# A change to a kernel

A Trainium2 kernel in Tile. Each change is traced through the code before it is run; then its result is given, and at the end why.

## The inputs

From the reference program:

~~~python
D_MODEL = 1024
BATCH = 1
SEQ = 256
DEPTH = 2
CHUNK = 64
Q_BLOCK = 128
PLE_DIM = 256
MLA_HEADS = 4
MLA_NOPE = 64
MLA_ROPE = 32
MLA_V = 64
MLA_Q_RANK = 192
MLA_KV_RANK = 128
ROPE_THETA = 10000.0
DIFF_HEADS = 4
DIFF_QK = 64
DIFF_V = 2 * DIFF_QK
SB_HEADS = 4
SB_D = 64
REL_BUCKETS = 32
REL_MAX_DIST = 128
N_EXPERTS = 16
N_GROUPS = 4
EXPERTS_PER_GROUP = N_EXPERTS // N_GROUPS
TOP_K = 2
D_EXPERT = 512
MLA_IN = MLA_Q_RANK + MLA_KV_RANK + MLA_ROPE
DIFF_IN = 2 * DIFF_HEADS * 2 * DIFF_QK + DIFF_HEADS * DIFF_V
SB_IN = 3 * SB_HEADS * SB_D
D_IN = MLA_IN + DIFF_IN + SB_IN
D_MIX = MLA_HEADS * MLA_V + DIFF_HEADS * DIFF_V + SB_HEADS * SB_D
DEEPNORM_ALPHA = (2 * DEPTH) ** 0.25
DEEPNORM_BETA = (8 * DEPTH) ** -0.25
EPS = 1e-5
NEG_INF = -1e30
GLA_HEADS = 4
GLA_DK = 128
GLA_DV = 128
GLA_QK = GLA_HEADS * GLA_DK
GLA_V = GLA_HEADS * GLA_DV
GLA_GATE_RANK = 16
GLA_GATE_NORM = 16.0
GLA_CHUNK = 64
GMLP_GROUPS = 4
GMLP_GROUP_CH = 128
GMLP_CHUNK = 128
MOBA_HEADS = 4
def setup_inputs(seed=0):
    out = dict(first_inputs(seed))
    for name, value in second_inputs(seed + 1).items():
        if name != "x":
            out[name + "_2"] = value
    return out
def setup_inputs(seed=0):
    import zlib
    import numpy as np
    out = dict(_drawn_inputs(seed))
    spreads = {}
    factors = {'mla_q_norm': 8.0,
     'mla_kv_norm': 4.767,
     'w_gate_up_2': 2.763,
     'b_gate_2': 7.772,
     'gla_norm_w_2': 27.333,
     'gmlp_ln_g_2': 51.629,
     'gmlp_ln_b_2': 48.596,
     'gmlp_b_s_2': 2.992}
    for name, (base, spread) in spreads.items():
        noise = np.random.default_rng([zlib.crc32(name.encode()), seed]).standard_normal(out[name].shape)
        drawn = base * np.exp(spread * noise) if base else spread * noise
        out[name] = __import__('jax').numpy.asarray(drawn.astype(out[name].dtype))
    for name, factor in factors.items():
        out[name] = (out[name] * factor).astype(out[name].dtype)
    return out
~~~

## The kernel

This version passes the check below. Parts that the changes do not touch are left out, as marked.

~~~python
import math
from contextlib import ExitStack
import numpy as np
import concourse.bass as bass
import concourse.tile as tile
from concourse import mybir
F32 = mybir.dt.float32
F32R = mybir.dt.float32r
BF16 = mybir.dt.bfloat16
I32 = mybir.dt.int32
AF = mybir.ActivationFunctionType
OP = mybir.AluOpType
# ... lines 13 to 15 left out
D = 1024
KD = 8
NE = 16
# ... lines 19 to 23 left out
O2 = dict(gq=0, gk=512, gv=1024, gg=1536, glr=2048, gu=2064, gvv=2576, mq=3088, mk=3600, mv=4112, gl=4624)
# ... lines 25 to 28 left out
def t5_thresholds():
    import jax
    import jax.numpy as jnp
# ... lines 32 to 37 left out
def level_order():
    tau = t5_thresholds()
    order, theta = [15], [-1e9]
    for j in range(14, -1, -1):
        order.append(j)
        theta.append(float(-tau[j] + 1))
    for j in range(1, 16):
        order.append(16 + j)
        theta.append(float(tau[j - 1]))
# ... lines 47 to 50 left out
def make_consts():
    cols = []
    def put(name, a):
        a = np.asarray(a, np.float32).reshape(128, -1)
        CONST_COLS[name] = (sum(c.shape[1] for c in cols), a.shape[1])
        cols.append(a)
# ... lines 57 to 75 left out
    half = np.arange(16, dtype=np.float32)
# ... lines 77 to 82 left out
    return np.ascontiguousarray(np.concatenate(cols, 1))
def tiled(w, cols):
    k = w.shape[0] // 128
    parts = [np.ascontiguousarray(w[:, a:b].reshape(k, 128, b - a).transpose(1, 0, 2)).reshape(-1) for a, b in cols]
    return np.concatenate(parts)
N2 = [(0, 512), (512, 1024)]
def prep(inp):
    g = {k: np.asarray(v) for k, v in inp.items()}
# ... lines 91 to 101 left out
    a["w_gate"] = np.concatenate([tiled(g["w_gate"][l, e], [(0, 512)]) for l in range(L) for e in range(NE)])
    a["w_up"] = np.concatenate([tiled(g["w_up"][l, e], [(0, 512)]) for l in range(L) for e in range(NE)])
    a["w_down"] = np.concatenate([tiled(g["w_down"][l, e], N2) for l in range(L) for e in range(NE)])
    a["ple_proj"] = np.concatenate([tiled(g["ple_proj"][l], N2) for l in range(L)])
    a["ple_gate"] = np.concatenate([tiled(g["ple_gate"][l], N2) for l in range(L)])
    a["w_in2"] = np.concatenate([tiled(g["w_in_2"][l], [(o, o + n) for _, o, n in W2_ORDER]) for l in range(L)])
# ... lines 108 to 114 left out
    a["rb"] = g["router_b"].reshape(1, 16)
    a["wgu"] = np.concatenate([g["w_gate_up_2"], g["b_gate_2"][:, None, :]], 1)
    a["wsT"] = g["gmlp_w_s_2"].transpose(0, 3, 1, 2)
    order, _ = level_order()
    rel = g["rel_bias"]
    a["lev"] = np.stack([rel[np.asarray(order)], rel[np.asarray([order[0]] + order[:-1])]])
    cols = []
    for l in range(L):
        qn = np.pad(g["mla_q_norm"][l], (0, 64)).reshape(2, 128).T
        cols += [qn, g["mla_kv_norm"][l][:, None], g["diff_subln"][l][:, None], g["gla_norm_w_2"][l][:, None],
                 g["gmlp_b_s_2"][l].T]
    a["pcol"] = np.concatenate(cols, 1)
    a["lnp"] = np.stack([np.stack([np.concatenate([g[f"ln{i}_{c}" + s][l] for c in "gb"]) for l in range(L) for i in (1, 2)])
                         for s in ("", "_2")]).reshape(8, 2048)
    a["gln"] = np.stack([np.concatenate([g["gmlp_ln_g_2"][l], g["gmlp_ln_b_2"][l]]) for l in range(L)])
    a["lam"] = np.stack([np.concatenate([g["diff_lambda_" + n][l] for n in ("q1", "k1", "q2", "k2")]) for l in range(L)])
    a["const"] = make_consts()
    return {k: np.ascontiguousarray(v) for k, v in a.items()}
PC = dict(qn=0, kvn=2, subln=3, gnw=4, bs=5)
PCW = 9
def bcast_rows(ap, n=128):
    return bass.AP(tensor=ap.tensor, offset=ap.offset, ap=[[0, n]] + [list(q) for q in ap.ap[1:]])
import bisect
def np_rearrange(m, pattern, **sizes):
    left, right = (s.strip() for s in pattern.split("->"))
    def groups(s):
        out, cur = [], None
        for tok in s.replace("(", " ( ").replace(")", " ) ").split():
            if tok == "(":
                cur = []
            elif tok == ")":
                out.append(cur)
                cur = None
            elif cur is not None:
# ... lines 149 to 152 left out
    gl, gr = groups(left), groups(right)
    size, full = dict(sizes), []
    for g, n in zip(gl, m.shape):
        known = 1
        free = None
# ... lines 158 to 162 left out
        if free is not None:
            size[free] = n // known
        full += [(a, size[a]) for a in g]
    names = [a for a, _ in full]
    v = m.reshape([n for _, n in full]).transpose([names.index(a) for g in gr for a in g])
    return v.reshape([int(np.prod([size[a] for a in g])) for g in gr])
_MIRROR = {}
SB, PS, DR = 0, 1, 2
class VT:
    count = 0
    def __init__(self, rec, pool, space, shape, dtype, name, tag, bufs, cls=None):
        self.cls = cls
        self.rec, self.pool, self.space, self.shape, self.dtype = rec, pool, space, tuple(shape), dtype
        self.name, self.tag, self.bufs, self.real = name, tag, bufs, None
        self.key = (id(pool), tag or name)
        self.left = 0
        self.free = 0.0
        self.acc = []
        rec.bufs[self.key] = bufs
        if self.shape not in _MIRROR:
            _MIRROR[self.shape] = np.arange(int(np.prod(shape)), dtype=np.int32).reshape(shape)
        self.width = int(np.prod(shape[1:]))
    def get(self):
        if self.real is None:
            kw = dict(tag=self.tag, bufs=self.bufs) if self.tag else {}
            self.real = self.pool.tile(list(self.shape), self.dtype, name=self.name, **kw)
        return self.real
class V:
    __slots__ = ("t", "m", "chain", "dtype")
    def __init__(self, t, m, chain, dtype):
        self.t, self.m, self.chain, self.dtype = t, m, chain, dtype
# ... lines 194 to 196 left out
    def __getitem__(self, k):
        return V(self.t, self.m[k], self.chain + (("i", k),), self.dtype)
    def rearrange(self, pat, **kw):
        return V(self.t, np_rearrange(self.m, pat, **kw), self.chain + (("r", (pat, kw)),), self.dtype)
    def to_broadcast(self, shape):
        return V(self.t, np.broadcast_to(self.m, shape), self.chain + (("b", shape),), self.dtype)
    def bitcast(self, dt):
        return V(self.t, self.m, self.chain + (("c", dt),), dt)
    def real(self):
        a = self.t.get()
        for k, v in self.chain:
# ... lines 208 to 211 left out
            elif k == "b":
                a = a.to_broadcast(list(v))
# ... lines 214 to 216 left out
    def region(self):
# ... lines 218 to 220 left out
        w = t.width
        z = (0,) * (self.m.ndim - 1)
        p0, p1 = int(self.m[(0,) + z]) // w, int(self.m[(-1,) + z]) // w + 1
        g = max(1, (w + 63) // 64)
        b = np.zeros(w // g + 1, np.uint8)
# ... lines 226 to 232 stand in the diff
        self.rec, self.name = rec, name
    def __getattr__(self, fn):
        return lambda *a, **k: self.rec.add(self.name, fn, a, k)
class Pool:
    def __init__(self, rec, real, space, bufs):
        self.rec, self.real, self.space, self.bufs = rec, real, space, bufs
    def tile(self, shape, dtype, name, tag=None, bufs=None, cls=None):
        t = VT(self.rec, self.real, self.space, shape, dtype, name, tag, bufs or self.bufs, cls)
        return V(t, _MIRROR[t.shape], (), dtype)
QUOTA = {"dense": 4}
ENGINES = ("tensor", "vector", "scalar", "gpsimd", "sync")
TICK = 10240 / 3
# ... lines 245 to 251 stand in the diff
        if self.sink is not None:
# ... lines 253 to 259 stand in the diff
        ins = [a for a in list(args[1:]) + [v for k, v in kw.items() if k not in ("out", "accum_out")] if isinstance(a, V)]
        outs = [a for a in outs if isinstance(a, V)]
# ... lines 262 to 268 stand in the diff
        for views, w in ((ins, False), (outs, True)):
            for v in views:
                t = v.t
                if t not in o.tiles:
                    o.tiles.append(t)
                r = v.region()
                for q, r2, w2 in t.acc:
                    if (w or w2) and q is not o and r[0] < r2[1] and r2[0] < r[1] and r[2] & r2[2]:
                        deps.add(q.i)
                if w:
                    t.acc = [x for x in t.acc if not (r[0] <= x[1][0] and x[1][1] <= r[1] and not (x[1][2] & ~r[2]))]
                t.acc.append((o, r, w))
        o.deps = deps
# ... lines 282 to 301 stand in the diff
        for o in ops:
            o.wait = len(o.deps)
            for d in o.deps:
                users[d].append(o)
        slots = {k: [0.0] * n for k, n in self.bufs.items()}
        count = {k: np.zeros(len(ops) + 1, np.int32) for k in self.bufs}
        last = {}
        for o in ops:
            for t in o.new:
                t.first = o.i
            for t in o.tiles:
# ... lines 313 to 345 stand in the diff
                    if t.cls and live.get(t.cls, 0) >= QUOTA[t.cls]:
                        return None
                    if count[t.key][front:t.first].max() >= self.bufs[t.key]:
                        return None
                f = slots[t.key]
# ... lines 351 to 366 stand in the diff
                if best is None or c < best[1] - slack:
                    best = (o, c, s)
                if c <= now + 1:
                    break
            return best
        while len(seq) < len(ops):
            best = None
            for e, lst in ready.items():
                if not lst:
                    continue
                if e not in best_of:
                    best_of[e] = pick(e)
                c = best_of[e]
                if c is not None and (best is None or c[1] < best[1]):
                    best = c
            if best is None:
                stuck = [(o.i, o.eng, o.fn, o.src, [(t.name, t.tag, len(slots[t.key])) for t in o.new]) for l in ready.values() for o in l][:20]
                raise RuntimeError(f"no order found at {len(seq)} of {len(ops)}: {stuck}")
# ... lines 385 to 391 stand in the diff
                    if t.cls:
                        live[t.cls] = live.get(t.cls, 0) + 1
                    if t.first > front:
                        count[t.key][front:t.first] += 1
                    best_of.clear()
            dur = o.dur
            if o.eng == "tensor":
                tick = int(s / TICK)
                if cols.get(tick - 1, 0.0) < 3060:
                    dur = 2 * o.dur
                cols[tick] = cols.get(tick, 0.0) + o.cols
            elif o.table and table not in o.table:
# ... lines 404 to 412 stand in the diff
            if o.nbytes:
                dma = max(dma, end + 1200.0) + o.nbytes / 345.0
                end = dma + 900.0
            o.end, o.s = end, s
            seq.append(o)
            done[o.i] = True
            if o.i == front:
                front += int(np.argmin(done[front:]))
                best_of.clear()
            for t in o.tiles:
                t.left -= 1
                t.free = max(t.free, end)
                if not t.left:
                    bisect.insort(slots[t.key], t.free + 60.0)
                    if t.cls:
                        live[t.cls] -= 1
                    best_of.clear()
            for u in users[o.i]:
                if o.nbytes:
                    r = end + 100.0
                elif u.eng != o.eng:
                    r = end + o.lat
                elif o.eng in ("vector", "scalar", "gpsimd"):
                    r = end + 130.0
                else:
                    r = end
                rtime[u.i] = max(rtime[u.i], r)
# ... lines 440 to 452 stand in the diff
        x = self.call(o.eng, o.fn, o.args, o.kw)
        DUMP.append((x.ins.name if hasattr(x, 'ins') else str(x), o.s, o.dur, o.eng, o.fn, o.i, o.src))
    def call(self, eng, fn, args, kw):
        r = lambda a: a.real() if isinstance(a, V) else a
        return getattr(getattr(self.tc.nc, eng), fn)(*[r(a) for a in args], **{k: r(v) for k, v in kw.items()})
    def run(self):
        import time
        t0 = time.time()
        seq = self.order()
        print('order', time.time() - t0, len(seq), self.span)
        with self.tc.manual_schedule():
            for o in seq:
                if o.fn == "if":
                    n = self.tc.nc.values_load(o.args[0].real(), min_val=0, max_val=S)
                    with self.tc.If(n > o.args[1]):
                        for c in o.body:
                            self.call(*c)
                else:
                    self.issue(o)
SLACK = {"vector": 150.0, "scalar": 150.0}
def cost(o, ins, outs):
    o.nbytes, o.cols, o.table = 0, 0.0, ()
    size = lambda v: v.m.size // v.m.shape[0]
    n = size(outs[0]) if outs else 1
    psum = any(v.t.space == PS for v in ins + outs)
    if o.fn == "dma_start":
        o.nbytes = (outs[0] if outs else ins[0]).m.size * 4
        return {"sync": 450.0, "scalar": 60.0}.get(o.eng, 1000.0), 0.0
    if o.eng == "tensor":
        if o.fn == "transpose":
            k = ins[0].shape[0]
            o.cols = 4.0 * k if False else 2.0 * k
            return 109.0 if k > 64 else 80.0, 200.0
        lhsT = o.args[1]
        m, rows = lhsT.shape[1], lhsT.shape[0] / 128
        if lhsT.dtype == F32R:
            d = max(0.4222 * n, 107.0 if m > 64 else 54.0)
        elif lhsT.dtype == BF16:
# ... lines 491 to 493 left out
        o.cols = d * 2.4 * rows
        return d, 200.0
    if o.eng == "scalar":
        if o.fn == "activation":
            o.table = TABLES.get(o.args[2].name if len(o.args) > 2 else o.kw["func"].name, ())
        d = 0.84 * n + (75.0 if psum else 95.0)
        return d + (93.0 if "accum_out" in o.kw else 0.0), 210.0
    if o.eng == "vector":
        two = o.fn in ("tensor_tensor", "tensor_add", "tensor_sub", "tensor_mul", "scalar_tensor_tensor", "bn_stats", "tensor_reduce",
                       "reciprocal")
        if o.fn in ("tensor_reduce", "bn_stats", "bn_aggr"):
            n = size(ins[0])
        if o.fn == "reciprocal":
# ... lines 507 to 510 left out
def trace_src():
    import sys
    f, out = sys._getframe(3), []
    while f is not None and len(out) < 3 and f.f_code.co_name != "build":
# ... lines 515 to 517 left out
class XT:
    def __init__(self, hi, lo):
        self.hi, self.lo = hi, lo
class HV:
    def __init__(self, f, k):
        self.f, self.k = f, k
    def __getitem__(self, key):
        _, h, n = key
        return self.f[h // 2].rearrange("p (h n) -> p h n", n=256)[0:self.k, h % 2, n]
class Model:
    def __init__(self, tc, A, ctx):
        self.nc, self.A = Recorder(tc), A
        def pool(n, kind=SB, **k):
            return Pool(self.nc, ctx.enter_context(tc.tile_pool(name=n, bufs=1, **k)), kind, 1)
        self.cp = pool("const")
        self.ring = pool("ring")
        self.acts = pool("acts")
        self.small = pool("small")
        self.work = pool("work")
# ... lines 537 to 539 left out
    def nm(self, s):
        self.n += 1
        return f"{s}_{self.n}"
    def ps(self, name="ps", cls=None):
        return self.pp.tile([128, 512], F32, name=self.nm(name), tag="ps", bufs=8, cls=cls)
    def t2k(self, name, dt=F32, bufs=21):
        return self.work.tile([128, 512], dt, name=self.nm(name), tag="t2k", bufs=bufs)
    def sm(self, cols, name="sm", dt=F32):
        assert cols <= 64
        if cols > 16:
            return self.small.tile([128, cols], dt, name=self.nm(name), tag="sm64", bufs=6)
        return self.small.tile([128, cols], dt, name=self.nm(name), tag="sm", bufs=40)
    def x4(self, name, shape=(128, 4, 256)):
        return self.acts.tile(list(shape), F32R, name=self.nm(name), tag="x4", bufs=12)
    def xT(self, name, nt=2):
        return XT([self.x4(name) for _ in range(nt)], [self.x4(name) for _ in range(nt)])
    def htile(self, name):
        return self.acts.tile([128, 2, 1024], F32, name=self.nm(name), tag="h", bufs=2)
    def wblock(self, ap, off, kt, nb):
        nc = self.nc
        out = []
        step = min(kt, 1024 // nb)
        for c in range(0, kt, step):
            kk = min(step, kt - c)
            raw = self.ring.tile([128, 1024], F32, name=self.nm("raw"), tag="raw", bufs=5)
            hi = self.ring.tile([128, 1024], F32R, name=self.nm("whi"), tag="whi", bufs=6)
            lo = self.ring.tile([128, 1024], F32R, name=self.nm("wlo"), tag="wlo", bufs=6)
            w = kk * nb
            nc.sync.dma_start(raw[:, :w], bass.AP(tensor=ap.tensor, offset=ap.offset + off + c * nb,
                                                  ap=[[kt * nb, 128], [1, w]]))
            nc.scalar.copy(hi[:, :w], raw[:, :w])
            nc.vector.tensor_sub(lo[:, :w], raw[:, :w], hi[:, :w])
            out.append((hi[:, :w].rearrange("p (k n) -> p k n", n=nb), lo[:, :w].rearrange("p (k n) -> p k n", n=nb), c, kk))
        return out
    def mm_ops(self, x, w):
        ops = []
        for hi, lo, c, kk in w:
            for j in range(kk):
                k = c + j
                ops += [(x.hi[k // 4][:, k % 4], hi[:, j]), (x.lo[k // 4][:, k % 4], hi[:, j])]
            for j in range(kk):
                k = c + j
                ops += [(x.hi[k // 4][:, k % 4], lo[:, j])]
        return ops
    def mm_tok(self, ps, x, w, t, nb, start=True, stop=True):
        ops = self.mm_ops(x, w)
        for i, (xx, ww) in enumerate(ops):
            self.nc.tensor.matmul(ps[:, :nb], xx[:, t * 128:(t + 1) * 128], ww[:, :nb],
                                  start=start and i == 0, stop=stop and i == len(ops) - 1)
    def mm_feat(self, out, x, w, c0, m):
        ops = self.mm_ops(x, w)
        for i, (xx, ww) in enumerate(ops):
            self.nc.tensor.matmul(out, ww[:, c0:c0 + m], xx, start=(i == 0), stop=(i == len(ops) - 1))
    def split_ps(self, hi, lo, ps, scale=None):
        nc = self.nc
        if scale is None:
            nc.scalar.copy(hi, ps)
            nc.vector.tensor_sub(lo, ps, hi)
# ... lines 598 to 624 stand in the diff
        return t
    def layernorm(self, acc, resid, lnp, hnew, x, t, alpha=ALPHA):
        nc = self.nc
        tt = [self.t2k("lnt") for _ in range(2)]
        st = self.sm(12, "st")
        for n in range(2):
            sl = slice(n * 512, n * 512 + 512)
            nc.vector.scalar_tensor_tensor(tt[n], resid[:, t, sl], alpha, acc[n], op0=OP.mult, op1=OP.add)
            nc.vector.bn_stats(st[:, n * 6:n * 6 + 6], tt[n])
        mv = self.sm(2, "mv")
        nc.vector.bn_aggr(mv, st.rearrange("p (a b) -> p a b", b=6))
        rs = self.rsqrt(mv[:, 1:2], 1e-5, 1)
        for n in range(2):
# ... lines 638 to 640 left out
            nc.vector.scalar_tensor_tensor(hnew[:, t, sl], tt[n], rs, lnp[:, 1024 + n * 512:1536 + n * 512],
                                           op0=OP.mult, op1=OP.add)
            if x is not None:
                self.feat(hnew[:, t, sl], x, n, t)
    def setup(self):
        nc, A = self.nc, self.A
# ... lines 647 to 649 left out
        self.c = {k: ct[:, o:o + n] for k, (o, n) in CONST_COLS.items()}
# ... lines 651 to 663 left out
        pos = self.cp.tile([128, 2, 2], I32, name="pos")
# ... lines 665 to 672 left out
        ki = self.sm(64, "ki", I32)
# ... lines 674 to 676 left out
        c1 = float(np.float32(6.28125))
        rest = 2 * math.pi - c1
        c2 = float((np.array([rest], np.float32).view(np.uint32) & np.uint32(0xFFFFF000)).view(np.float32)[0])
        c3 = float(np.float32(rest - c2))
        r = ang
        for cc in (c1, c2, c3):
            r2 = self.sm(64, "rr")
            nc.vector.scalar_tensor_tensor(r2, kf, -cc, r, op0=OP.mult, op1=OP.add)
            r = r2
        PI, TP, LIM = math.pi, 2 * math.pi, 3.1415925
        def wrap(v):
            for cmp, sgn, lim in ((OP.is_gt, -TP, PI), (OP.is_lt, TP, -PI)):
# ... lines 689 to 698 left out
        nc.vector.tensor_scalar(rc, r, PI / 2, None, op0=OP.add)
# ... lines 700 to 707 left out
    def load_x(self):
        nc, A = self.nc, self.A
        x = self.xT("x")
        for i in range(2):
            raw = self.ring.tile([128, 4, 256], F32, name=self.nm("raw"), tag="raw", bufs=5)
            nc.sync.dma_start(raw, A["xT"][:, 4 * i:4 * i + 4])
            nc.scalar.copy(x.hi[i], raw)
            nc.vector.tensor_sub(x.lo[i], raw, x.hi[i])
# ... lines 716 to 718 left out
    def rope(self, dst, src, kind, t, heads):
# ... lines 720 to 722 left out
        s4 = src.rearrange("p h (a b) -> p h a b", a=2)
        a = self.work.tile([128, heads, 2, 16], F32, name=self.nm("ropa"), tag="rop", bufs=6)
        b = self.work.tile([128, heads, 2, 16], F32, name=self.nm("ropb"), tag="rop", bufs=6)
# ... lines 726 to 729 left out
    def attn(self, q, k, scale, mask):
# ... lines 731 to 743 left out
        mx, sm, nm = self.sm(8, "mx"), self.sm(8, "sum"), self.sm(8, "nm")
# ... lines 745 to 747 left out
        nc.vector.tensor_scalar(nm, mx, -scale, None, op0=OP.mult)
# ... lines 749 to 777 left out
        ps = self.ps("pT")
# ... lines 779 to 788 left out
    def feat(self, src, x, n, t, scale=None):
# ... lines 790 to 795 left out
    def setup1(self):
        nc, A = self.nc, self.A
# ... lines 798 to 847 left out
        self.rb = self.cp.tile([128, 16], F32, name="rb")
# ... lines 849 to 863 left out
    def mixers1(self, l, x):
        nc, A = self.nc, self.A
# ... lines 866 to 954 left out
        mx, sm = self.sm(16, "dmx"), self.sm(16, "dsm")
        nm = self.sm(16, "dnm")
# ... lines 957 to 1007 left out
        for t in range(2):
# ... lines 1009 to 1030 left out
            for i in range(2):
                pv = pt.rearrange("p (a b) -> p a b", b=128)[:, 2 * i:2 * i + 2]
                ks = slice(2, 4) if i == 0 else slice(0, 2)
                self.split_ps(mixT.hi[i][:, ks, tsl], mixT.lo[i][:, ks, tsl], pv, sl1)
        w = wb(3)
        sq_, sk_ = self.t2k("sbq"), self.t2k("sbk")
        for i, (a, sc) in enumerate(((sq_, 0.125), (sk_, 1.0))):
# ... lines 1038 to 1051 left out
        for par in range(2):
# ... lines 1053 to 1057 left out
            for j in range(2):
                o = zA[par][:, j * 256:(j + 1) * 256]
                b = zB[par][:, j * 128:(j + 1) * 128]
                kk, qq = sk_[r, j * 256:(j + 1) * 256], sq_[r, j * 256:(j + 1) * 256]
                nc.tensor.matmul(o, kk[:, 0:128], qq, start=False, stop=True, skip_group_check=True)
                nc.tensor.matmul(b, kk[:, 128:256], qq[:, 128:256], start=False, stop=True, skip_group_check=True)
        zs = [(zB[0], 256), (zB[1], 256), (zA[0], 512), (zA[1], 512)]
        sp = []
        for z, n in zs:
# ... lines 1067 to 1071 left out
            nc.vector.scalar_tensor_tensor(e, z, 0.0, e, op0=OP.max, op1=OP.add)
# ... lines 1073 to 1087 left out
        self.split_ps(mixT.hi[1][:, 2:4], mixT.lo[1][:, 2:4], p.rearrange("p (a b) -> p a b", b=256))
        return mixT
    def wo_ln(self, l, h, mixT, keep_tok=True):
        nc, A = self.nc, self.A
        lnp = self.load_lnp(2 * l)
        ww = [self.wblock(A["w_o"], l * D * D + n * D * 512, 8, 512) for n in range(2)]
        hn = self.htile("h1")
        x1 = self.xT("x1")
        acc = {}
        for n in range(2):
            for t in range(2):
                acc[n, t] = self.ps("wo", "dense")
                self.mm_tok(acc[n, t], mixT, ww[n], t, 512)
        for t in range(2):
            self.layernorm([acc[0, t], acc[1, t]], h, lnp, hn, x1, t)
        return hn, x1
    def route(self, x):
        nc = self.nc
        lg = self.sm(32, "lg")
        for t in range(2):
            p = self.ps("router")
            ts = slice(t * 128, t * 128 + 128)
            for k in range(8):
                nc.tensor.matmul(p[:, 0:32], x.hi[k // 4][:, k % 4, ts], self.rw[:, k, :], start=k == 0, stop=True,
                                 skip_group_check=True)
                nc.tensor.matmul(p[:, 0:16], x.lo[k // 4][:, k % 4, ts], self.rw[:, k, 0:16], start=False, stop=True,
# ... lines 1114 to 1118 left out
        nc.vector.tensor_scalar(sc, sc, 0.5, 0.5, op0=OP.mult, op1=OP.add)
        sel = self.sm(32, "sel")
        nc.vector.tensor_tensor(sel.rearrange("p (t e) -> p t e", e=16), sc.rearrange("p (t e) -> p t e", e=16),
                                self.rb[:, None, :].to_broadcast([128, 2, 16]), op=OP.add)
# ... lines 1123 to 1135 left out
        nc.vector.scalar_tensor_tensor(s2, f1, -1e9, sel, op0=OP.mult, op1=OP.add)
# ... lines 1137 to 1147 left out
        gate, den = self.sm(32, "gate"), self.sm(2, "den")
        nc.vector.tensor_mul(gate, sc, pick)
        g3 = gate.rearrange("p (t e) -> p t e", e=16)
        nc.vector.tensor_reduce(den, g3, axis=AX.X, op=OP.add)
# ... lines 1152 to 1156 left out
        nc.tensor.matmul(p[:, 16:32], self.c["sut"], pick[:, 16:32], start=False, stop=True)
        nc.tensor.matmul(p[:, 32:48], self.c["ones"], pick[:, 0:16], start=True, stop=False)
        nc.tensor.matmul(p[:, 32:48], self.c["ones"], pick[:, 16:32], start=False, stop=True)
        slot = self.sm(32, "slot")
        nc.vector.scalar_tensor_tensor(slot, p[:, 0:32], 1.0, pick, op0=OP.add, op1=OP.mult)
        most = self.small.tile([128, 1], I32, name=self.nm("most"), tag="most", bufs=2)
        nc.vector.tensor_reduce(most, p[:, 32:48], axis=AX.X, op=OP.max)
        return gate, slot, most
    def moe_rest(self, l, x, gate, slot, r, cap):
        nc, A = self.nc, self.A
        gr = self.sm(32, "grest")
        nc.vector.scalar_tensor_tensor(gr, slot, float(cap), gate, op0=OP.is_gt, op1=OP.mult)
        for e in range(NE):
            wg = self.wblock(A["w_gate"], (l * NE + e) * D * 512, 8, 512)
            sg = []
            for t in range(2):
                p = self.ps("rg", "dense")
                self.mm_tok(p, x, wg, t, 512)
                a = self.t2k("rg")
                nc.scalar.activation(a, p, AF.Silu)
                sg.append(a)
            wu = self.wblock(A["w_up"], (l * NE + e) * D * 512, 8, 512)
            hT = []
            for t in range(2):
                hT.append(XT(*([self.t2k("rh", F32R).rearrange("p (k t) -> p k t", t=128)] for _ in range(2))))
                p = self.ps("ru", "dense")
                self.mm_tok(p, x, wu, t, 512)
                nc.vector.scalar_tensor_tensor(sg[t], p, gr[:, t * 16 + e:t * 16 + e + 1], sg[t], op0=OP.mult, op1=OP.mult)
                self.feat(sg[t], hT[t], 0, 0)
            for n in range(2):
                wd = self.wblock(A["w_down"], ((l * NE + e) * 2 + n) * 512 * 512, 4, 512)
                for t in range(2):
                    p = self.ps("ry", "dense")
                    self.mm_tok(p, hT[t], wd, 0, 512)
                    sl = slice(n * 512, n * 512 + 512)
                    nc.vector.scalar_tensor_tensor(r[:, t, sl], p, 2.0, r[:, t, sl], op0=OP.mult, op1=OP.add)
    def ple(self, l, x, r):
        nc, A = self.nc, self.A
        ph, pl = (self.t2k(n, F32R).rearrange("p (k t) -> p k t", k=2) for n in ("pTh", "pTl"))
        raw = self.ring.tile([128, 2, 256], F32, name=self.nm("raw"), tag="raw", bufs=5)
        nc.sync.dma_start(raw, A["pT"][l])
        nc.scalar.copy(ph, raw)
        nc.vector.tensor_sub(pl, raw, ph)
        px = XT([ph], [pl])
        for n in range(2):
            w = self.wblock(A["ple_gate"], l * D * D + n * D * 512, 8, 512)
# ... lines 1203 to 1209 left out
            w = self.wblock(A["ple_proj"], l * 256 * D + n * 256 * 512, 2, 512)
            for t in range(2):
                p = self.ps("pp", "dense")
                self.mm_tok(p, px, w, t, 512)
                nc.vector.scalar_tensor_tensor(th[t], th[t], 1.0, p, op0=OP.add, op1=OP.mult)
                sl = slice(n * 512, n * 512 + 512)
                nc.vector.tensor_add(r[:, t, sl], r[:, t, sl], th[t])
    def moe(self, l, h, x, cap=CAP):
        nc, A = self.nc, self.A
        ht = XT([self.x4("hth", (128, 1024)) for _ in range(2)], [self.x4("htl", (128, 1024)) for _ in range(2)])
        for t in range(2):
            nc.scalar.copy(ht.hi[t], h[:, t])
            nc.vector.tensor_sub(ht.lo[t], h[:, t], ht.hi[t])
        gate, slot, most = self.route(x)
# ... lines 1224 to 1230 stand in the diff
        nc.vector.tensor_copy(g2[:, :, 0], gate)
        nc.vector.tensor_sub(g2[:, :, 1], gate, g2[:, :, 0])
        XG, OH = {}, {}
        def onehot(g):
            OH[g] = [self.t2k("oh", F32R).rearrange("p (e s) -> p e s", s=128) for _ in range(2)]
            for t in range(2):
                s = slot[:, t * 16 + g * 4:t * 16 + g * 4 + 4, None].to_broadcast([128, 4, 128])
                nc.vector.tensor_tensor(OH[g][t], s, self.c["iota"][:, None, :].to_broadcast([128, 4, 128]), op=OP.is_equal)
        def gather(g):
            onehot(g)
            XG[g] = [self.x4("xg", (128, 2, 4, 128)) for _ in range(4)]
            for k in range(8):
                p = self.ps("xg")
                for i, src in enumerate((ht.hi, ht.lo)):
                    for t in range(2):
                        nc.tensor.matmul(p[:, i * 256:(i + 1) * 256], src[t][:, k * 128:(k + 1) * 128],
                                         OH[g][t][:, :, 0:64], start=t == 0, stop=t == 1)
                o = XG[g][k // 2][:, k % 2].rearrange("p e (i s) -> p i e s", i=2)
                i = p.rearrange("p (i e s) -> p i e s", i=2, e=4)
                if k % 2:
                    nc.scalar.copy(o, i)
                else:
                    nc.vector.tensor_copy(o, i)
# ... lines 1254 to 1259 stand in the diff
            xg = XG[e // 4]
            p = self.ps("st")
            for t in range(2):
                nc.tensor.transpose(p[:, t * 128:(t + 1) * 128], OH[e // 4][t][:, e % 4].bitcast(F32), self.ident)
            for t in range(2):
                nc.tensor.matmul(p[:, 256:258], OH[e // 4][t][:, e % 4], g2[:, t * 16 + e, :], start=t == 0, stop=t == 1)
            st = self.t2k("st", F32R)[:, 0:256]
            nc.scalar.copy(st, p[:, 0:256])
            gw = self.sm(1, "gw")
            nc.vector.tensor_reduce(gw, p[:, 256:258], axis=AX.X, op=OP.add)
            gu = []
            for i, name in enumerate(("w_gate", "w_up")):
                w = self.wblock(A[name], (l * NE + e) * D * 512, 8, 512)
                p = self.ps("gu", "dense")
                ops = [(c + j, part[:, j]) for hi, lo, c, kk in w for part in (hi, lo) for j in range(kk)]
                for q, (k, ww) in enumerate(ops):
                    nc.tensor.matmul(p, xg[k // 2][:, k % 2, e % 4, :], ww, start=q == 0, stop=q == len(ops) - 1)
# ... lines 1277 to 1286 left out
                                     start=True, stop=True)
            sg, hid = self.t2k("sg")[:, 0:256], self.t2k("hid")[:, 0:256]
            nc.scalar.activation(sg, p[:, 0:256], AF.Silu)
            nc.vector.tensor_mul(hid, sg, p[:, 256:512])
            hT = self.t2k("hT", F32R).rearrange("p (f i s) -> p f i s", i=2, s=64)
# ... lines 1292 to 1312 stand in the diff
        hn, x1 = self.wo_ln(l, h, mixT)
        r, acc = self.moe(l, hn, x1, cap)
        lnp = self.load_lnp(2 * l + 1)
        h2 = self.htile("h2")
        x2 = self.xT("x2")
        for t in range(2):
            self.layernorm([acc[0, t], acc[1, t]], r, lnp, h2, x2, t, alpha=0.5)
        return h2, x2
    def block2(self, l, h, x, last):
        nc, A = self.nc, self.A
        off = l * D * 7696
        wat = {}
        for name, _, n in W2_ORDER:
            wat[name] = (off, n)
            off += D * n
        def wb(name):
            o, n = wat[name]
            return self.wblock(A["w_in2"], o, 8, n)
        pc = self.pcol[:, l * PCW:(l + 1) * PCW]
        gln = [self.t2k("gln") for _ in range(2)]
# ... lines 1333 to 1342 left out
        for t in range(2):
# ... lines 1344 to 1347 left out
            st = self.sm(6)
            nc.vector.bn_stats(st, v)
            mv = self.sm(2)
            nc.vector.bn_aggr(mv, st)
            rs = self.rsqrt(mv[:, 1:2], 1e-5, 1)
            nc.vector.scalar_tensor_tensor(v, v, mv[:, 0:1], gln[0], op0=OP.subtract, op1=OP.mult)
            nc.vector.scalar_tensor_tensor(v, v, rs, gln[1], op0=OP.mult, op1=OP.add)
# ... lines 1355 to 1364 left out
        for t in range(2):
# ... lines 1366 to 1369 left out
            for g in range(4):
                sl = slice(g * 128, g * 128 + 128)
                nc.vector.scalar_tensor_tensor(u[t][:, sl], p[:, sl], pc[:, PC["bs"] + g:PC["bs"] + g + 1], u[t][:, sl],
                                               op0=OP.add, op1=OP.mult)
            self.feat(u[t], bT, 0, t)
        w = wb("glr")
        lr = self.work.tile([17, 256], F32, name=self.nm("lr"), tag="lr", bufs=1)
# ... lines 1377 to 1438 left out
        at = []
        for t in range(2):
            p = self.ps("at")
# ... lines 1442 to 1457 left out
        st = []
# ... lines 1459 to 1569 left out
        acc = {}
        ww = [self.wblock(A["w_out"], l * D * D + n * D * 512, 8, 512) for n in range(2)]
# ... lines 1572 to 1580 left out
        acc = {(n, t): self.ps("ff") for n in range(2) for t in range(2)}
# ... lines 1582 to 1636 left out
~~~

## The check

Each version is built for the chip and then run in the instruction-level simulator with its race detector on. The run must end, and the outputs must be finite and agree with the reference within bounds. A version can fail by a data race, a semaphore race, a deadlock, NaN or inf, wrong values, a read of memory that it has not written, or a refusal by the build. The simulator fills memory that was never written with NaN and refuses most reads of bytes that still belong to an earlier tile. Tile gives a tile its slot at its first write; tiles of one tag take their slots in the order in which the code first writes them, while other ready work may be reordered; a deadlock over slots is found when the kernel is built.

## Change 1, to the kernel above

~~~diff
--- before.py
+++ after.py
@@ -226,7 +226,7 @@
         b[(self.m[0] % w) // g] = 1
         return p0, p1, int.from_bytes(np.packbits(b).tobytes(), "little")
 class Op:
-    __slots__ = ("i", "eng", "fn", "args", "kw", "dur", "lat", "deps", "users", "new", "tiles", "epoch", "wait", "prio", "table", "cols", "body",
+    __slots__ = ("i", "eng", "fn", "args", "kw", "dur", "lat", "deps", "users", "new", "tiles", "epoch", "room", "wait", "prio", "table", "cols", "body",
                  "nbytes", "end", "s", "src")
 class Engine:
     def __init__(self, rec, name):
@@ -245,7 +245,7 @@
 TABLES = {"Exp": ("exp", "ln"), "Tanh": ("exp",), "Ln": ("ln",), "Silu": ("silu",), "Gelu": ("gelu",), "Sin": ("sin",)}
 class Recorder:
     def __init__(self, tc):
-        self.tc, self.ops, self.bufs, self.epoch, self.prio, self.sink = tc, [], {}, 0, 0, None
+        self.tc, self.ops, self.bufs, self.sink = tc, [], {}, None
         self.tensor, self.vector, self.scalar, self.gpsimd, self.sync = (
             Engine(self, n) for n in ("tensor", "vector", "scalar", "gpsimd", "sync"))
     def add(self, eng, fn, args, kw):
@@ -253,7 +253,7 @@
             self.sink.append((eng, fn, args, kw))
             return
         o = Op()
-        o.i, o.eng, o.fn, o.args, o.kw, o.epoch, o.body = len(self.ops), eng, fn, args, kw, self.epoch, None
+        o.i, o.eng, o.fn, o.args, o.kw, o.room, o.body = len(self.ops), eng, fn, args, kw, (), None
         outs = [args[0]] if "out" not in kw else [kw["out"]]
         if kw.get("accum_out") is not None:
             outs.append(kw["accum_out"])
@@ -262,7 +262,7 @@
         self.link(o, ins, outs)
         o.dur, o.lat = cost(o, ins, outs)
         o.src = trace_src()
-        o.prio = o.i + self.prio
+        o.prio = o.i
         self.ops.append(o)
     def link(self, o, ins, outs):
         deps, o.tiles = set(), []
@@ -282,20 +282,22 @@
         o.new = [t for t in o.tiles if not t.left]
         for t in o.tiles:
             t.left += 1
-    def branch(self, value, limit, body):
+    def branch(self, value, limit, body, room):
         o = Op()
-        o.i, o.eng, o.fn, o.args, o.kw, o.epoch = len(self.ops), "all", "if", (value, limit), {}, self.epoch + 1
+        o.i, o.eng, o.fn, o.args, o.kw, o.src = len(self.ops), "branch", "if", (value, limit), {}, "branch"
         self.sink = []
         body()
         o.body, self.sink = self.sink, None
+        own = lambda x: isinstance(x, V) and not x.t.left
+        keys = {x.t.tag: x.t.key for _, _, a, k in o.body for x in list(a) + list(k.values()) if own(x)}
         ins = [value]
         for _, _, a, k in o.body:
             ins += [x for x in list(a) + list(k.values()) if isinstance(x, V) and x.t.left]
         outs = [x for _, _, a, k in o.body for x in a[:1] if isinstance(x, V) and x.t.left]
+        o.room = [(keys[tag], n) for tag, n in room.items()]
         self.link(o, ins, outs)
-        o.dur, o.lat, o.prio, o.nbytes, o.cols, o.table = 600.0, 0.0, o.i, 0, 0.0, ()
+        o.dur, o.lat, o.prio, o.nbytes, o.cols, o.table = 200.0, 0.0, o.i, 0, 0.0, ()
         self.ops.append(o)
-        self.epoch += 2
     def order(self):
         ops = self.ops
         users = [[] for _ in ops]
@@ -313,33 +315,28 @@
                 last[t] = o.i
         for t, e in last.items():
             count[t.key][t.first:e + 1] += 1
+        for o in ops:
+            for k, n in o.room:
+                count[k][o.i] += n
         done = np.zeros(len(ops) + 1, bool)
         front = 0
         held = set()
         live = {}
-        left_epoch = {}
-        for o in ops:
-            left_epoch[o.epoch] = left_epoch.get(o.epoch, 0) + 1
         clock = {e: 0.0 for e in ENGINES}
         dma, table, cols = 0.0, None, {}
-        ready = {e: [] for e in ENGINES + ("all",)}
-        epoch = min(left_epoch)
-        later = {}
+        ready = {e: [] for e in ENGINES + ("branch",)}
         rtime = [0.0] * len(ops)
         seq = []
         best_of = {}
         def push(o):
-            if o.epoch > epoch:
-                later.setdefault(o.epoch, []).append(o)
-            else:
-                bisect.insort(ready[o.eng], o, key=lambda o: o.prio)
-                best_of.pop(o.eng, None)
+            bisect.insort(ready[o.eng], o, key=lambda o: o.prio)
+            best_of.pop(o.eng, None)
         for o in ops:
             if not o.wait:
                 push(o)
         def slot_time(o):
             s = 0.0
-            for t in o.new:
+            for t in o.tiles:
                 if t in held:
                     continue
                 if t.first > front:
@@ -351,16 +348,20 @@
                 if not f:
                     return None
                 s = max(s, f[0])
+            for k, n in o.room:
+                if len(slots[k]) < n:
+                    return None
+                s = max(s, slots[k][n - 1])
             return s
         def pick(e):
             now = clock.get(e, 0.0)
             slack = SLACK.get(e, 0.0)
             best = None
             for o in ready[e][:80]:
-                s = slot_time(o) if o.new else 0.0
+                s = slot_time(o)
                 if s is None:
                     continue
-                s = max(s, rtime[o.i], max(clock.values()) if e == "all" else now)
+                s = max(s, rtime[o.i], now)
                 c = s
                 if e == "scalar" and o.table and table not in o.table:
                     c += 1500.0
@@ -385,7 +386,7 @@
             o, _, s = best
             ready[o.eng].remove(o)
             best_of.pop(o.eng, None)
-            for t in o.new:
+            for t in o.tiles:
                 if t not in held:
                     slots[t.key].pop(0)
                     held.add(t)
@@ -404,9 +405,9 @@
                 dur += 1283.0
                 table = o.table[0]
             end = s + dur
-            if o.eng == "all":
+            if o.eng == "branch":
                 for e in clock:
-                    clock[e] = end
+                    clock[e] = max(clock[e], s) + o.dur
                 best_of.clear()
             else:
                 clock[o.eng] = end
@@ -440,13 +441,6 @@
                 u.wait -= 1
                 if not u.wait:
                     push(u)
-            left_epoch[o.epoch] -= 1
-            while epoch in left_epoch and not left_epoch[epoch]:
-                del left_epoch[epoch]
-                if left_epoch:
-                    epoch = min(left_epoch)
-                    for u in later.pop(epoch, []):
-                        push(u)
         self.span = max(o.end for o in seq)
         return seq
     def issue(self, o):
@@ -598,27 +592,25 @@
         else:
             nc.scalar.activation(hi, ps, AF.Copy if not isinstance(scale, V) else AF.Identity, scale=scale)
             nc.vector.scalar_tensor_tensor(lo, ps, scale, hi, op0=OP.mult, op1=OP.subtract)
-    def rsqrt(self, v, eps, n, mul=None):
+    def rsqrt(self, v, eps, n, mul=1.0):
         nc = self.nc
         x = self.sm(n, "rx")
-        if mul is None:
-            nc.vector.tensor_scalar(x, v, eps, None, op0=OP.add)
-        else:
-            nc.vector.tensor_scalar(x, v, mul, eps, op0=OP.mult, op1=OP.add)
+        nc.vector.tensor_scalar(x, v, mul * 2.0 ** 26, eps * 2.0 ** 26, op0=OP.mult, op1=OP.add)
         i = self.sm(n, "ri", I32)
         nc.vector.tensor_scalar(i, x.bitcast(I32), 1, None, op0=OP.logical_shift_right)
-        y = self.sm(n, "ry")
-        nc.vector.tensor_scalar(y.bitcast(I32), i, -1.0, float(0x5f3759df), op0=OP.mult, op1=OP.add)
-        for _ in range(3):
+        z = self.sm(n, "rz")
+        nc.vector.tensor_scalar(z.bitcast(I32), i, -1.0, float(0x5f3759df - 2 ** 31), op0=OP.mult, op1=OP.add)
+        for k in (3.0, 12.0, 768.0):
             a = self.sm(n, "ra")
-            nc.vector.tensor_mul(a, y, y)
-            b = self.sm(n, "rb")
-            nc.vector.tensor_mul(b, a, x)
-            nc.vector.tensor_scalar(b, b, -0.5, 1.5, op0=OP.mult, op1=OP.add)
-            y2 = self.sm(n, "ry")
-            nc.vector.tensor_mul(y2, y, b)
-            y = y2
-        return y
+            if n == 1:
+                nc.vector.scalar_tensor_tensor(a, z, x, z, op0=OP.mult, op1=OP.mult)
+            else:
+                nc.vector.tensor_mul(a, z, z)
+                nc.vector.tensor_mul(a, a, x)
+            z2 = self.sm(n, "rz")
+            nc.vector.scalar_tensor_tensor(z2, a, -k, z, op0=OP.add, op1=OP.mult)
+            z = z2
+        return z
     def load_lnp(self, row):
         t = self.acts.tile([128, 2048], F32, name=self.nm("lnp"), tag="lnp", bufs=1)
         self.nc.scalar.dma_start(t, bcast_rows(self.A["lnp"][row:row + 1]))
@@ -1224,7 +1216,8 @@
         r = self.htile("r")
         for t in range(2):
             nc.scalar.activation(r[:, t], h[:, t], AF.Copy, scale=2.0 * ALPHA)
-        nc.branch(most[0:1, 0:1], cap, lambda: self.moe_rest(l, x, gate, slot, r, cap))
+        nc.branch(most[0:1, 0:1], cap, lambda: self.moe_rest(l, x, gate, slot, r, cap),
+                  dict(raw=5, whi=6, wlo=6, t2k=10, ps=8, sm64=1))
         if cap < CAP:
             nc.vector.scalar_tensor_tensor(slot, slot, float(cap), slot, op0=OP.is_le, op1=OP.mult)
         g2 = self.small.tile([128, 32, 2], F32R, name=self.nm("g2"), tag="g2", bufs=1)
@@ -1254,6 +1247,23 @@
         gather(0)
         self.ple(l, x, r)
         acc = {(n, t): self.ps("acc") for n in range(2) for t in range(2)}
+        def down(e, st, hT):
+            ys = []
+            for n in range(2):
+                w = self.wblock(A["w_down"], ((l * NE + e) * 2 + n) * 512 * 512, 4, 512)
+                p = self.ps("y")
+                ops = [(c + j, part[:, j]) for hi, lo, c, kk in w for part in (hi, lo) for j in range(kk)]
+                for q, (k, ww) in enumerate(ops):
+                    nc.tensor.matmul(p, hT[:, k].rearrange("p i s -> p (i s)"), ww, start=q == 0, stop=q == len(ops) - 1)
+                yh, yl = self.t2k("yh", F32R), self.t2k("yl", F32R)
+                self.split_ps(yh, yl, p)
+                ys.append((yh, yl))
+            for t in range(2):
+                for n in range(2):
+                    for q in range(2):
+                        nc.tensor.matmul(acc[n, t], st[:, t * 128:(t + 1) * 128], ys[n][q], start=e == 0 and q == 0,
+                                         stop=e == NE - 1 and q == 1)
+        pend = []
         for e in range(NE):
             if e % 4 == 2 and e < 14:
                 gather(e // 4 + 1)
@@ -1292,21 +1302,10 @@
             h3 = hid.rearrange("p (f s) -> p f s", s=64)
             nc.scalar.copy(hT[:, :, 0], h3)
             nc.vector.tensor_sub(hT[:, :, 1], h3, hT[:, :, 0])
-            ys = []
-            for n in range(2):
-                w = self.wblock(A["w_down"], ((l * NE + e) * 2 + n) * 512 * 512, 4, 512)
-                p = self.ps("y")
-                ops = [(c + j, part[:, j]) for hi, lo, c, kk in w for part in (hi, lo) for j in range(kk)]
-                for q, (k, ww) in enumerate(ops):
-                    nc.tensor.matmul(p, hT[:, k].rearrange("p i s -> p (i s)"), ww, start=q == 0, stop=q == len(ops) - 1)
-                yh, yl = self.t2k("yh", F32R), self.t2k("yl", F32R)
-                self.split_ps(yh, yl, p)
-                ys.append((yh, yl))
-            for t in range(2):
-                for n in range(2):
-                    for q in range(2):
-                        nc.tensor.matmul(acc[n, t], st[:, t * 128:(t + 1) * 128], ys[n][q], start=e == 0 and q == 0,
-                                         stop=e == NE - 1 and q == 1)
+            pend.append((e, st, hT))
+            if e:
+                down(*pend.pop(0))
+        down(*pend.pop(0))
         return r, acc
     def block1(self, l, h, x, cap=CAP):
         mixT = self.mixers1(l, x)
~~~

### Trace

1. The hunks, in order.
   - `Op.__slots__` gains "room"; `Recorder.__init__` loses `epoch` and `prio`; `add` sets `o.room = ()` and `o.prio = o.i`.
   - `branch` takes `room`, uses engine name "branch", and drops the epoch barrier.
   - `order` adds `room` to `count`, removes epochs, asks slots for `o.tiles` in place of `o.new`, and moves clocks differently at a branch.
   - `rsqrt` is rewritten (tag "sm", tiles rx, ri, rz, ra).
   - `moe` passes `dict(raw=5, whi=6, wlo=6, t2k=10, ps=8, sm64=1)`.
   - `moe` moves the down projection into `down` and runs it one expert late, touching t2k, ps, raw, whi, wlo and `acc`.

2. Attributes. The printed uses of epoch are all removed. `add` sets `room`. `branch` sets `room` and `src`, and `link` sets `deps`, `new` and `tiles`. `ready` has a "branch" list. `clock.get(e, 0.0)` gives 0 for it, and the branch path does not reach `clock[o.eng] = end`. No missing field is visible.

3. Does `keys[tag]` exist for every room tag? `own` takes body tiles with `left` equal to 0. The body writes raw, whi, wlo (`wblock`), "rg" and "rh" (t2k), "rg" from `self.ps` (ps), and `gr = self.sm(32)`, which is sm64 since 32 > 16. While the sink is set, `add` returns before `link`, so their `left` stays 0. All six keys are present.

4. Without the barrier, what orders the If against its neighbours? `ins` holds `most` and every body view with `left` above 0: x, gate, slot, r and the identity used in `feat`. `outs` holds first arguments that are outer tiles, which is `r`. `link` then adds edges both ways.
   - The Copy activations into `r` precede the If, and `ple`'s `tensor_add` on `r` follows it.
   - The later overwrite `scalar_tensor_tensor(slot, slot, float(cap), ...)`, where `cap < CAP` lets it be recorded, follows the body's read of `slot`, because `w or w2` holds.
   - Semaphores come from Tile on the issued sequence. Each data relation has an edge.

5. Can the If meet full pools and hang? `count[k][o.i] += n` reserves at the branch index b. A tile whose first op lies after the front is refused if `count[front:t.first].max() >= bufs`.
   - For ps, count[b] is 8 plus live tiles, so no ps tile that starts after b is taken before the If. `acc`, written later, cannot hold banks across it.
   - raw, whi and wlo are likewise at 5, 6 and 6.
   - When the front reaches b, every op before b is issued, and tiles whose last op is before b are back in `slots`. The router's p dies at `slot` and `most`.
   - gate and slot are live in sm64: 2 + 1 = 3 of 6 from the printed code. t2k has 10 reserved of 21, with no printed t2k tile crossing b.
   
   Thus `len(slots[k]) < n` is false at the front, and the If is orderable.

6. Can the body itself run short? `wblock` at kt=8, nb=512 uses step 2, so four whi and four wlo. The next block needs four more of six, and the first four end with the preceding `mm_tok`, earlier in program order. t2k holds sg 2 and rh 4, six in all. ps use is one projection tile at a time plus `feat`'s. The room of 10 covers the six; `feat`'s own lines are left out.

7. Does `o.tiles` break allocation? An op taking an already held tile skips it. If two disjoint writers of one tile are reordered, the earlier issued one now pops the slot and the second finds the tile in `held`. `count[front:t.first] += 1` covers the early span. An input tile is held through its dependency. No slot is popped twice.

8. `rsqrt` constants. x = 2^26·(v·mul + eps).
   - The seed is −i + (0x5f3759df − 2^31) = −i − 550020641. For v = 1, x is about 2^26, bits 0x4C800000, i = 641728512, sum −1191749153. That is above −2^31, so it fits int32.
   - Adding −2^31 flips the sign bit, so z = −y0. VectorE computes integers through fp32, as the Trainium skill's VectorE page states. Rounding at this size is 128 units of the last place, harmless in a seed accurate to a few percent.

9. The three trips, with y the true iterate and y' = y(3 − xy²)/2.
   - k=3: (xy0² − 3)(−y0) = 2·y1.
   - k=12: a = 4x·y1², (4x·y1² − 12)(2y1) = −16·y2.
   - k=768: a = 256x·y2², (256x·y2² − 768)(−16y2) = 8192·y3.
   
   The result is 2^13·rsqrt(2^26·w) = rsqrt(w) with w = v·mul + eps. Sign and scale both come out right after exactly three trips.

10. Operands. With n = 1, `scalar_tensor_tensor(a, z, x, z)` has x as an fp32 [128,1] scalar, z·x·z. With n > 1, two tensor multiplies write `a` and then multiply it in place at identical addresses. All are SBUF tiles starting at partition 0, the same quadrant. A caller that omits mul gets 1.0. Each tile is written before it is read: rx, then ri, then rz, ra.

11. `down` over the loop. e=0 appends and skips; e=1 appends, then pops 0; e=8 pops 7; e=15 pops 14; the last call pops 15. Each expert runs once, in order, so `start=e == 0 and q == 0` is each bank's first matmul and `stop` at 15 is the last. Edges on `acc` keep the order among writes. TensorE PSUM writes land in issue order per the Trainium skill's PSUM page.

12. Which values does the delayed call see? `st` and `hT` come as arguments from `pend`, not from loop variables, and `e` is a parameter, so the w_down offset uses the right expert. `w`, `p` and `ops` are local. `xg` and `OH` are not read in `down`, so x4 lifetimes do not grow.

13. Slots for the delay. Near the end of expert e, t2k holds OH up to 4, the previous st and hT (2), the current st and hT (2), and yh/yl 4: 12 of 21. During gate/up, printed tiles give OH 4, previous 2, st 1, sg, hid, hT, ten, plus a few in the lines left out around 1277. ps holds acc 4 and transient tiles. The y tile comes after gate/up tiles are consumed in program order, so four banks remain for transients as before. Slot pressure stays below the limit on what is printed.

14. The riskiest new access is the If body using slots without a barrier. It is closed by `count[k][o.i] += n` together with `if len(slots[k]) < n`. The next is the scaled Newton chain, closed by the 8192 factor. No fault is found; the residue is the left-out lines in `feat` and the gate/up middle. The forecast is that the version passes.

Verdict before the run: it passes the check (chance of passing: 87 in 100).

### Result

The version deadlocked.

~~~text
DeadlockException: Deadlock detected!
Tile rg_421_1998 (needed by I-1946, BassTileConditionalBlock from kernel.py::461) is waiting for a slot of tag 't2k' of pool 'work' (bufs=21); only 11 of that tag's slots are held (by gln_4375_128, gln_4376_132, gln_5132_138, gln_5133_140, oh_1241_1930, wgu_4377_134, wgu_5134_142, wsT_4378_136, wukv_2236_126, wuq_2234_122, wuq_2235_124), but this control-flow block can't start until as many are free as its body uses.
If the tiles on a line above must be live at the same time, raise bufs= for their tag or give some of them another tag.
  line 1632, in kernel: with tile.TileContext(nc) as tc:
~~~

## Trying a fix

The message says the If cannot start: `rg_421_1998`, its first t2k tile, needs t2k, and the block wants as many free as its body uses. Eleven of 21 are held, so ten are free, exactly the change's `t2k=10`. The held names, from `oh_1241` to `gln_5133`, are numbered after the body's, so all are tiles taken ahead of the If, which the removed epoch barrier had prevented. The body writes six t2k tiles per expert, 96 over 16 experts. Trace step 6 counts six live at once, but Tile evidently demands more than ten; likely it charges the body up to `bufs`. The reservation must cover that demand. Setting 21 matches raw, whi, wlo and ps, which already reserve everything, and keeps the barrier removed for other work.

~~~diff
--- before.py
+++ after.py
@@ -1218,5 +1218,5 @@
             nc.scalar.activation(r[:, t], h[:, t], AF.Copy, scale=2.0 * ALPHA)
         nc.branch(most[0:1, 0:1], cap, lambda: self.moe_rest(l, x, gate, slot, r, cap),
-                  dict(raw=5, whi=6, wlo=6, t2k=10, ps=8, sm64=1))
+                  dict(raw=5, whi=6, wlo=6, t2k=21, ps=8, sm64=1))
         if cap < CAP:
             nc.vector.scalar_tensor_tensor(slot, slot, float(cap), slot, op0=OP.is_le, op1=OP.mult)
~~~

With 21 counted at the branch index, no later t2k tile can be taken before the If, and the block finds the whole tag free. The new risk is a t2k tile that must live across a branch: `order` would then find no order. None of the eleven names at this If is such a tile, and both layers share the code. A fault hidden behind this build error remains possible, but a pass is likely. Chance of passing: 82 in 100.

The patched version passed the check.

The run confirms that reserving all 21 lets the build finish and the check pass; it does not show that 11 to 20 would fall short. The patched version was not run on a chip. The patch cures the fault and gives up early t2k writes ahead of the If; other early work stays. The try's range "from `oh_1241` to `gln_5133`" is false at its upper end: `wgu_5134` is numbered higher. The lines that make the `wuq`, `wukv`, `wgu` and `wsT` tiles are left out, so the try's claim that none of the eleven lives across a branch rests partly on unprinted code; the run bears it out, since with 21 reserved such a tile would have left `order` without an order.

## Why change 1 failed

A Tile block that allocates its own tiles starts only when Tile finds free, for each tag, what the whole body asks. The message states that rule. The recorder's test `len(slots[k]) < n` answers only for the figure in the dict, and that figure was below Tile's.

Before the change, `if o.epoch > epoch` in `push` held back every op recorded after the branch until the branch was done, so no later tile could hold a slot at that point.

On a chip. The build stops while the instructions are being ordered, so no program exists and nothing reaches a chip.

The trace in hindsight. Step 6 went wrong: "The room of 10 covers the six". Six is the number of t2k tiles that the body writes for one expert. It was assumed, unchecked, that Tile asks for no more than that number before an If, although the printed `with self.tc.If(n > o.args[1]):` left the body's tiles to Tile's own allocation. The same dict gives raw, whi, wlo and ps their full `bufs`, and t2k not. That contrast was the place to stop.

Step 5's "no printed t2k tile crossing b" holds only in program order. `gln = [self.t2k("gln") for _ in range(2)]` is printed, and `count[t.key][front:t.first].max() >= self.bufs[t.key]` admits such tiles before the branch as long as the reservation there is below `bufs`. Its test `len(slots[k]) < n` speaks only for the recorder. Step 13 omits these early holders too. Step 14 is false where it says that the body's use of slots without a barrier "is closed by" the two recorder lines: with 10 for t2k they reserved less than Tile asked for. The patched version keeps both lines and changes only that figure.

To carry over. When a change lets later tiles be issued before a Tile If whose body allocates its own tiles, compare the slots left free for each tag with what Tile demands for the whole body, not with the body's live peak in written order.
